# A change to a kernel

A Trainium2 kernel in raw Bass. Each change is traced through the code before it is run; then its result is given, and at the end why.

## The inputs

From the reference program:

~~~python
D_MODEL = 1024
BATCH = 1
SEQ = 1024
DEPTH = 2
CHUNK = 64
CONV_W = 4
EPS = 1e-6
F32 = jnp.float32
GDN_HEADS = 4
GDN_DK = 128
GDN_DV = 128
GDN_W = GDN_HEADS * GDN_DV
SSD_HEADS = 16
SSD_P = 64
SSD_N = 128
SSD_GROUPS = 2
SSD_W = SSD_HEADS * SSD_P
RET_HEADS = 4
RET_DK = 128
RET_DV = 128
RET_W = RET_HEADS * RET_DV
ROPE_BASE = 10000.0
MIX_W = GDN_W + SSD_W + RET_W
GDN_SIZES = [GDN_HEADS * GDN_DK, GDN_HEADS * GDN_DK, GDN_W, GDN_W, GDN_HEADS, GDN_HEADS]
SSD_SIZES = [SSD_W, SSD_GROUPS * SSD_N, SSD_GROUPS * SSD_N, SSD_W, SSD_HEADS]
RET_SIZES = [RET_HEADS * RET_DK, RET_HEADS * RET_DK, RET_W, RET_W]
IN_SIZES = GDN_SIZES + SSD_SIZES + RET_SIZES
N_IN = sum(IN_SIZES)
GDN_CONV_CH = 2 * GDN_HEADS * GDN_DK + GDN_W
SSD_CONV_CH = SSD_W + 2 * SSD_GROUPS * SSD_N
kernel_name = "hybrid_gdn_ssd_retention_parallel_groups"
_drawn_inputs = setup_inputs
def setup_inputs(seed: int = 0) -> dict:
    key = jax.random.key(seed)
    ks = jax.random.split(key, 16)
    nrm = jax.random.normal
    def inv_softplus_dt(k, shape):
        dt = jnp.exp(jax.random.uniform(k, shape, F32, np.log(1e-3), np.log(1e-1)))
        return dt + jnp.log(-jnp.expm1(-dt))
    return {
        "x": nrm(ks[0], (BATCH, SEQ, D_MODEL), F32),
        "pre_norm": 1.0 + 0.05 * nrm(ks[1], (DEPTH, D_MODEL), F32),
        "post_norm": 1.0 + 0.05 * nrm(ks[2], (DEPTH, D_MODEL), F32),
        "w_in": nrm(ks[3], (DEPTH, D_MODEL, N_IN), F32) * D_MODEL ** -0.5,
        "gdn_conv": nrm(ks[4], (DEPTH, CONV_W, GDN_CONV_CH), F32) * CONV_W ** -0.5,
        "gdn_A_log": jnp.log(jax.random.uniform(ks[5], (DEPTH, GDN_HEADS), F32, 1.0, 16.0)),
        "gdn_dt_bias": inv_softplus_dt(ks[6], (DEPTH, GDN_HEADS)),
        "gdn_norm": 1.0 + 0.05 * nrm(ks[7], (DEPTH, GDN_DV), F32),
        "ssd_conv": nrm(ks[8], (DEPTH, CONV_W, SSD_CONV_CH), F32) * CONV_W ** -0.5,
        "ssd_conv_b": 0.02 * nrm(ks[9], (DEPTH, SSD_CONV_CH), F32),
        "ssd_A_log": jnp.log(jax.random.uniform(ks[10], (DEPTH, SSD_HEADS), F32, 1.0, 16.0)),
        "ssd_dt_bias": inv_softplus_dt(ks[11], (DEPTH, SSD_HEADS)),
        "ssd_D": 1.0 + 0.1 * nrm(ks[12], (DEPTH, SSD_HEADS), F32),
        "ssd_norm": 1.0 + 0.05 * nrm(ks[13], (DEPTH, SSD_W), F32),
        "ret_norm": 1.0 + 0.05 * nrm(ks[14], (DEPTH, RET_DV), F32),
        "w_out": nrm(ks[15], (DEPTH, MIX_W, D_MODEL), F32) * MIX_W ** -0.5,
    }
def setup_inputs(seed=0):
    import zlib
    import numpy as np
    out = dict(_drawn_inputs(seed))
    spreads = {}
    factors = {'gdn_norm': 2.947, 'ret_norm': 3.054, 'ssd_conv_b': 3.076}
    for name, (base, spread) in spreads.items():
        noise = np.random.default_rng([zlib.crc32(name.encode()), seed]).standard_normal(out[name].shape)
        drawn = base * np.exp(spread * noise) if base else spread * noise
        out[name] = __import__('jax').numpy.asarray(drawn.astype(out[name].dtype))
    for name, factor in factors.items():
        out[name] = (out[name] * factor).astype(out[name].dtype)
    return out
~~~

## The kernel

This version passes the check below. Parts that the changes do not touch are left out, as marked.

~~~python
from contextlib import ExitStack
import numpy as np
import concourse.bass as bass
from concourse import mybir
ALU = mybir.AluOpType
ACT = mybir.ActivationFunctionType
F32 = mybir.dt.float32
F32R = mybir.dt.float32r
P = 128
D, SEQ, DEPTH = 1024, 1024, 2
HALF = 512
NT = HALF // P
KD = D // P
PARTS = DEPTH * SEQ // HALF
EPS = 1e-6
GH, SH, RH = 4, 16, 4
SG, SP = 2, 64
HG = SH // SG
DK = 128
NDEC = GH + SH
NSM = GH + NDEC
LEVELS = 7
TAPS = 4
GROUPS = 4
PC = 256
N_GDN_PC, N_GZ, N_BC, N_SZ, N_SX, N_RET = 6, 2, 2, 2, 2, 8
PIECES = ([("gz", 0)] + [("gdn", i) for i in range(4)] + [("gz", 1)] + [("gdn", i) for i in range(4, N_GDN_PC)]
# ... lines 28 to 30 left out
AT = {piece: i for i, piece in enumerate(PIECES)}
W_RING = 2
Q = KD
SBUF = 224 * 1024 - 1
UNITS = D // PC
SLOTS = 2
MIX_BANKS = (2, 3, 4, 5, 6)
LAM = [1.0 - 2.0 ** (-5.0 - h) for h in range(RH)]
C_ID, C_UP, C_LOW, C_ONE, C_PW = 0, 128, 256, 384, 512
C_PW2 = C_PW + 8
C_ZERO = C_PW2 + 8
C_LEV = C_ZERO + 4
C_DM = C_LEV + LEVELS * 128
C_QD = C_DM + RH * 128
C_KD = C_QD + RH * 128
C_END = C_KD + RH
ROPE = NT * (DK // 2 + DK)
Q_CONV, Q_BIAS, Q_PRE, Q_MIX = 0, 96, 108, 116
Q_END = Q_MIX + 16
R_A, R_DT, R_D, R_END = 0, NDEC, 2 * NDEC, 2 * NDEC + SH
def constants():
    c = np.zeros((P, C_END), np.float32)
    r = np.arange(P)
    c[:, C_ID:C_ID + P] = np.eye(P)
    c[:, C_UP:C_UP + P] = r[:, None] <= r[None, :]
    c[:, C_LOW:C_LOW + P] = r[:, None] > r[None, :]
    c[:, C_ONE:C_ONE + P] = 1.0
    for k in range(LEVELS):
        b = 1 << k
        same = (r[:, None] // (2 * b)) == (r[None, :] // (2 * b))
        upper = same & (r[:, None] // b % 2 == 0) & (r[None, :] // b % 2 == 1)
# ... lines 62 to 70 left out
    half = DK // 2
# ... lines 72 to 108 left out
def front_steps():
    out = []
    def add(step, *needs):
        out.append((step, needs))
# ... lines 113 to 120 left out
    for p in range(PARTS):
        for i, piece in enumerate(PIECES):
            for half in range(2):
# ... lines 124 to 148 left out
                        add(("small_turn", p))
                    if (i, half, q) == (2, 0, 3):
                        add(("small2", p))
                if (i, half) == (0, 1):
                    add(("small", p))
    return out
def make_plan():
    mix = [s for p in range(PARTS) for s in mixing_steps(p)]
    front = front_steps()
    plan, at, outs, tail = [], {}, [], []
    clock = {"pe": 0, "act": 0, "dve": 0, "pool": 0, "port": 0, "dma": 0, "table": None}
    def run(engine, work, *after, shared=False):
        begin = max([clock[engine], clock["port"] if shared else 0] + [at.get(e, 0) for e in after])
        clock[engine] = begin + work
        if shared:
            clock["port"] = begin + work - 100
        return clock[engine] + 60
    def act(work, *after, table=None):
        if table and table != clock["table"]:
            clock["table"] = table
            work += TABLE
        return run("act", work, *after)
    def dma(work, *after):
        return run("dma", work, *after) + 1700
    def load_piece(n, after=()):
        for half in range(2):
            at["w_in", n, half] = dma(MB if n // len(PIECES) % 2 else MB // 2, *after)
    def needs(step):
# ... lines 177 to 196 left out
        if k == "split_out":
            return [("raw", out_no(step))]
        if k in ("gdn_decay", "gdn_turn"):
            return [("small2", p) if k == "gdn_decay" else ("silu", 24 * p + 3 * r[0] + 2)]
        if k == "gdn_x0":
            return [("xt", p, r[0])]
        if k == "gdn_p":
# ... lines 204 to 222 left out
        if k == "x_turn":
            return [("silu", 24 * p + 19 + 4 * r[0])]
        if k == "ssd_l":
            return [("xt_ssd", p, *r)]
        if k == "ssd_exp":
            return [("ssd_diff", p, *r)]
        if k == "ssd_mask":
# ... lines 230 to 253 left out
    def play(step):
        k, p = step[:2]
        r = step[2:]
        after = needs(step)
        pe = lambda w: run("pe", w, *after, "banks")
        dve = lambda w, *e: run("dve", w, *e)
        both = lambda w, *e: run("dve", w, *e, shared=True)
        pool = lambda w, *e: run("pool", w, *e, shared=True)
        def mark(name, time):
            at[name] = time
        def put(name, time, engine, work):
            at["_"] = time
            at[name] = run(engine, work, "_")
# ... lines 267 to 286 left out
            mark("n", act(470, "n", table="exp"))
            mark(("small_turn", p), dve(4200, "n"))
        elif k == "small2":
            mark("n", pe(600))
            mark(("small2", p), act(620, "n", table="exp"))
        elif k == "proj":
            i, half, q = r
            n = len(PIECES) * p + i
            end = pe(SLICE)
# ... lines 296 to 331 left out
                    at["unit", u + 1] = dma(MB // 2, "n")
            mark(("acc", p, r[2]) if r[0] == GROUPS - 1 and r[1] == UNITS - 1 else "n", dve(640, "n"))
        elif k == "gdn_decay":
            mark("n", pe(4 * TURN))
            mark("n", dve(640, "n"))
            mark("n", both(640, "n"))
            mark("n", act(600, "n", table="exp"))
            mark(("et", p, r[0]), pool(1290, "n"))
        elif k == "gdn_turn":
            mark("n", pe(12 * TURN))
            mark("n", act(1100, "n"))
# ... lines 343 to 379 left out
            mark("n", pe(LINE) + 100)
            mark(("gdn_oo", p, r[0]), pe(LINE) + 100)
            mark(("state", p, *r), dve(300, "n"))
        elif k == "gdn_fin1":
            mark("n", dve(650, *after))
            both(650, "n")
            mark(("gdn_squares", p, r[0]), act(600, "n"))
        elif k in ("gdn_fin2", "ret_fin2"):
# ... lines 388 to 403 left out
                mark("n", pe(4 * TURN) + 100)
                mark(("xt_ssd", p, r[0], c), act(500, "n"))
        elif k == "ssd_l":
            mark("n", pe(8 * TURN))
            mark("x", both(600))
            pool(1050, "x")
            mark("n", dve(1250, "n"))
            mark(("ssd_diff", p, *r), both(700, "n"))
        elif k == "ssd_exp":
            mark(("ssd_exp", p, *r), act(1060, *after, table="exp"))
        elif k == "ssd_mask":
            mark(("ssd_lg", p, *r), both(1200, *after))
        elif k == "ssd_y":
            g, c = r
            mark("z", pe(4 * LINE))
            mark("y", pe(8 * LINE))
            mark("w", pe(4 * LINE))
            dve(640, "z")
            both(700)
            mark("x", pool(1050))
# ... lines 424 to 467 left out
    done, smalls = {("small", -1)}, -1
# ... lines 469 to 472 left out
    def bank_due(step):
        tags = [tag for pool, tag in bank_uses(step) if pool == "mix"]
        times = []
        for j, tag in enumerate(tags):
            n = len(held) + j - len(MIX_BANKS)
            if 0 <= n < len(held):
                times.append(at.get(("emptied", held[n]), FAR) - 440 * j)
        return max(times, default=0)
    def emit(step):
        plan.append(step)
        at["banks"] = bank_due(step)
        play(step)
        done.add(step)
        for pool, tag in bank_uses(step):
            if pool == "mix":
                held.append(tag)
                if (step[0], tag[-1]) != ("gdn_turn", "v"):
                    at["emptied", tag] = clock["act" if emptied_by_act(step, tag) else "dve"] + 60
        if step[0] == "gdn_x0":
            at["emptied", ("gdn_turn", *step[1:], "v")] = clock["dve"] + 60
        if step[0] == "split_small":
            nonlocal smalls
            smalls = step[1]
        for chain, s in side_steps(step):
            sides[chain].append(s)
        if step[0] == "out" and step[4] == NT // 2 - 1:
            p, u = divmod(out_no(step) + 1, GROUPS * UNITS)
            if p % 2 == 0 and p < PARTS:
                sides["unit"].append(("split_out", p, *divmod(u, UNITS)))
        if step[0] == "mix_turn":
            outs.extend(("out", *step[1:3], u, tp) for u in range(UNITS) for tp in range(NT // 2))
    def known(step):
        k, p = step[:2]
        r = step[2:]
        need = {"gdn_turn": lambda: half_after(p, AT["gdn", (3 * r[0] + 2) // 2], (3 * r[0] + 2) % 2),
                "gdn_decay": lambda: ("small2", p),
                "split_out": lambda: ("small2", p) if r == (0, 0) else None,
                "gdn_p": lambda: ("gdn_fin1", p, r[0] - 1) if r[1] == 1 and r[0] else None,
                "gdn_fin1": lambda: ("proj", p, AT["gz", r[0] // 2], 1, Q - 1),
# ... lines 512 to 525 left out
        return need is None or need in done
    def due(step):
        return max([at.get(e, 0) for e in needs(step)] + [bank_due(step)])
    mix_at = front_at = apart = 0
    while mix_at < len(mix) or front_at < len(front) or outs or turns or any(sides.values()):
# ... lines 531 to 540 left out
        step = mix[mix_at] if mix_at < len(mix) and known(mix[mix_at]) else None
# ... lines 542 to 546 left out
        wait = due(step) - now if step else OUT_WAIT + 1
        late = not front_needs and due(front[front_at][0]) > now + LATE
        stuck = any(n and n[0] not in ("split", "rescale") for n in front_needs) or front_at == len(front)
        unit = outs[0] if outs and ("small", smalls) in done and (outs[0][1] % 2 or ("split_out", *outs[0][1:4]) in done) else None
        if unit and due(unit) <= now + NEAR and (late or stuck or wait > OUT_WAIT and apart >= APART):
            emit(outs.pop(0))
            apart = 0
# ... lines 554 to 557 left out
        elif front_needs and front_needs[0] and front_needs[0][0] in ("split", "rescale"):
# ... lines 559 to 565 left out
    return plan
def emptied_by_act(step, tag):
    k = step[0]
    return (k in ("small", "small2", "gdn_x0", "x_turn") or k == "gdn_p" and tag != step
            or (k, tag[-1]) in (("gdn_turn", "q"), ("gdn_s", "q"), ("bc_turn", 0), ("ret_turn", "k")))
def half_after(p, i, half):
    return ("proj", p, i + half, 1 - half, Q - 1)
OUT_WAIT = 2500
LATE = 1000
SPLIT_FROM = 7
APART = 10
NEAR = 300
FAR = 1e12
SLICE, LINE, TURN, UNIT, TABLE, MB = 705, 224, 109, 24 * 119, 1283, 3200
TAIL = (PARTS * GROUPS - 1) * UNITS
def out_no(step):
    return (step[1] * GROUPS + step[2]) * UNITS + step[3]
def unit_split_no(u):
    return u - GROUPS * UNITS * ((u // (GROUPS * UNITS) + 1) // 2)
def split_no(n):
    return n - len(PIECES) * ((n // len(PIECES) + 1) // 2)
def loads_done(n):
    return sum(32 if m // len(PIECES) % 2 else 16 for m in range(n % W_RING, n + 1, W_RING))
def kept_done(n):
    return sum(32 for m in range(n % W_RING, n + 1, W_RING) if m // len(PIECES) % 2 == 0)
def slot_of(p, i, half):
    kind = PIECES[i][0]
    if kind == "gdn":
        return 10 * p + (2 * PIECES[i][1] + half) // 3
    if kind == "sx":
        return 10 * p + 4 + PIECES[i][1]
    if kind == "ret":
        return 10 * p + 6 + PIECES[i][1] // 2
    return None
def slot_reader(n):
    p, j = divmod(n, 10)
    if j < 4:
        return ("gdn_gram", p, j)
    if j < 6:
        return ("x_turn", p, j - 4)
    return ("ret_o", p, j - 6, NT - 1)
def gate_of(p, i):
    kind = PIECES[i][0]
    return {"gz": 4 * p, "sz": 4 * p + 1 + (PIECES[i][1] if kind == "sz" else 0), "ret": 4 * p + 3}.get(kind)
def frees(p, i, half):
    need = []
    n = slot_of(p, i, half)
    if n is not None and n >= SLOTS:
        need.append(slot_reader(n - SLOTS))
    g = gate_of(p, i)
    if g is not None and g >= 2:
        need.append(("mix_turn", (g - 2) // 4, (g - 2) % 4))
    if PIECES[i][0] == "bc" and p:
        need.append(("ssd_y", p - 1, SG - 1, NT - 1))
    return need
def no_state(step):
    return step[1] % 2 == 0 and step[3] == 0
def bank_uses(step):
    k = step[0]
    if k == "norm":
        return [("mix", (*step, j)) for j in range(2)]
    if k in ("small", "small_turn", "small2", "gdn_decay", "gdn_x0", "gdn_xx", "gdn_v"):
        return [("mix", step)]
    if k == "gdn_p":
        return [("mix", step)] + [("mix", (*step, "t"))] * (step[3] > 1)
# ... lines 631 to 645 left out
        return [("mix", (*step, j)) for j in range(2)]
    if k == "x_turn":
        return [("mix", (*step, c)) for c in range(NT)]
    if k == "ssd_l":
        return [("mix", (*step, j)) for j in range(2)]
    if k == "ssd_y":
        return [("mix", (*step, j)) for j in "zyw"]
    if k == "ret_turn":
# ... lines 654 to 659 left out
def hybrid_kernel(nc, x, w_in, w_small, w_out, cons, rope, pars, rows, post_norm, out):
# ... lines 661 to 668 left out
            counts[pool] += 1
    x1 = nc.dram_tensor("x_mid", (SEQ, D), F32, kind="Internal").ap()
    wo_split = nc.dram_tensor("wo_split", (GROUPS * UNITS, 2, P, 4 * PC), F32, kind="Internal").ap()
    w_split = nc.dram_tensor("w_split", (len(PIECES), 2, P, KD * PC), F32, kind="Internal").ap()
    with ExitStack() as ctx:
        def sb(name, *shape, dtype=F32):
            return ctx.enter_context(nc.sbuf_tensor(name, [P, *shape], dtype))
        def sem(name):
            return ctx.enter_context(nc.semaphore(name))
        ps = ctx.enter_context(nc.psum_tensor("ps", [P, 8, 512], F32))
        at = -(-(SBUF - nc.sbuf_bytes_remaining) // 32) * 32
# ... lines 680 to 685 left out
        con = sb("con", C_END)
# ... lines 687 to 705 left out
        dt = sb("dt", NT, NDEC)
        dg = sb("dg", NT, NDEC)
        dec = sb("dec", 3, NT, NDEC)
        cum = sb("cum", NT, NDEC)
        ss = sb("ss", 16)
        fss = sb("fss", NT)
        rs = sb("rs", 16)
# ... lines 713 to 717 left out
        et = sb("et", GH, NT, P)
# ... lines 719 to 723 left out
        flat = wk[:, :, :, :].rearrange("p a c n -> p (a c n)")
# ... lines 725 to 728 left out
        LGs = (flat[:, 4096:5120], flat[:, 5120:6144])
# ... lines 730 to 736 left out
        smT = flat[0:NSM, 2560:3072]
        small = flat[:, 3072:3072 + NT * NSM].rearrange("p (t n) -> p t n", t=NT)
        rot = raw[:, 0, 0:512]
        filled = [sem(f"filled{b}") for b in range(8)]
        emptied = [sem(f"emptied{b}") for b in range(8)]
        loaded = sem("consts_loaded")
        w_in_sem = [[sem(f"piece_loaded{i}_{j}") for j in range(2)] for i in range(W_RING)]
# ... lines 744 to 749 left out
        last_in = [sem(f"x_last_loaded{i}") for i in range(NT)]
        pars_in, later = sem("pars_loaded"), sem("later_consts_loaded")
        xf_in = sem("xf_loaded")
        x_stored = [sem(f"x_stored{t}") for t in range(NT)]
        rope_in, post_in = sem("rope_loaded"), sem("post_loaded")
        act_step, dve_step, pool_step = sem("act_step"), sem("dve_step"), sem("pool_step")
        names = ["nega_ready", "x_squares", "x_rstd", "x_normed", "sm_abs", "sm_exp", "sm_beta_exp", "sm_decays",
                 "conv_begun", "conv_done", "silu_done", "gdn_k_squares", "gdn_sums", "gdn_rstd", "gdn_diff", "gdn_exp", "gdn_et", "gdn_xt", "gdn_kq", "o_gated",
                 "gdn_used", "o_squares", "o_mean", "o_rstd", "o_mixed", "ssd_diff", "ssd_exp", "ssd_lg", "ssd_xdt", "ssd_xw", "ssd_xd",
                 "ssd_state", "ssd_ygated", "ssd_squares", "ssd_chunk_squares", "ssd_mean", "ssd_rstd", "ssd_mixed", "ret_rot", "ret_sum", "ret_kd",
                 "gdn_state", "ret_state", "f_squares", "f_rstd", "f_done",
                 "states_clear", "w_hi_ready", "w_lo_ready", "wsm_hi_ready", "wsm_lo_ready",
                 "wo_hi_ready", "wo_lo_ready", "mix_hi"]
        S = {n: sem(n) for n in names}
        ident = con[:, C_ID:C_ID + P]
        upper = con[:, C_UP:C_UP + P]
        lower = con[:, C_LOW:C_LOW + P]
        ones = con[:, C_ONE:C_ONE + P]
        pw = con[:, C_PW:C_PW + 8]
        pw2 = con[:, C_PW2:C_PW2 + 8]
        def bank(tag):
            return ps[:, bank_of[tag], :]
        def bank4(tag, n=NT):
            return bank(tag).rearrange("p (c n) -> p c n", c=n)
        def wait_filled(eng, tag):
            eng.wait_ge(filled[bank_of[tag]], use_of[tag] + 1)
        def wait_emptied(eng, tag):
            eng.wait_ge(emptied[bank_of[tag]], use_of[tag] + 1)
        def empty(ins, tag):
            ins.then_inc(emptied[bank_of[tag]], 1)
        def over_rows(a, n=NT):
            return a.unsqueeze(1).broadcast_to([P, n, a.shape[1]])
        def over_cols(a, m=P):
            return a.unsqueeze(2).broadcast_to([P, a.shape[1], m])
# ... lines 784 to 797 left out
        where = {s: i for i, s in enumerate(plan)}
        units, loads = [], []
# ... lines 800 to 832 left out
        for p in range(PARTS):
            loads.append((where["mix_turn", p, 2], p, ("post", p)))
            loads.append((where["gdn_decay", p, 0], p, ("rope", p)))
        loads.append((-3, PARTS, ("later", 0)))
        loads.sort()
        block = ctx.enter_context(nc.Block())
        def ssd_before(s):
            m = NT * (SG * s[1] + s[2]) + s[3] - 1
            return ("ssd_y", m // (NT * SG), m // NT % SG, m % NT)
        def slot_wait(eng, n):
            if n is None or n < SLOTS:
                return
            r = slot_reader(n - SLOTS)
            if r[0] == "gdn_gram":
                wait_filled(eng, (*r, 1))
                eng.wait_ge(S["gdn_kq"], GH * r[1] + r[2] + 1)
            elif r[0] == "x_turn":
                wait_filled(eng, (*r, NT - 1))
            else:
                wait_filled(eng, r)
        def gate_wait(eng, G):
            if G >= 2:
                wait_filled(eng, ("mix_turn", (G - 2) // 4, (G - 2) % 4, NT - 1))
        def x_rows(p, t):
            r = (p % 2) * HALF + t * P
            return (x if p < 2 else x1)[r:r + P, :]
        def tail_parts(u):
            at = (slice(None), u // 2, slice(u % 2 * 4 * PC, (u % 2 + 1) * 4 * PC))
            return w_hi[at], w_lo[at]
        def kept_units(n):
            return sum(units[m][0] == "out" and units[m][1] % 2 == 0 for m in range(n % 2, n + 1, 2))
        @block.sync
        def _(sp):
            for _, n, key in loads:
# ... lines 867 to 893 left out
                    if p:
                        sp.wait_ge(S["ret_sum"], 2 * RH * p)
                    sp.dma_start(rp[:], rope[p % 2]).then_inc(rope_in, 16)
                elif kind == "store":
                    t = key[2]
                    sp.wait_ge(S["f_done"], NT * p + t + 1)
                    r = (p % 2) * HALF + t * P
# ... lines 901 to 949 left out
        def loaded_unit(eng, u):
            n = unit_no[u]
            eng.wait_ge(wo_in[n % 2], 16 * (n // 2 + 1))
        def wsm_parts(p):
            r, n = unit_no["small", p] % 2, KD * NSM
            return wo[:, r, 0:n], wo_parts[:, r, 0:n], wo_parts[:, r, n:2 * n]
        @block.tensor
        def _(pe):
            last_use = {}
            def opened(tag):
                if use_of[tag]:
                    pe.wait_ge(emptied[bank_of[tag]], use_of[tag])
                return bank(tag)
            def close(ins, tag):
                ins.then_inc(filled[bank_of[tag]], 1)
            def mm(o, a, b, start=True, stop=True):
                return nc.tensor.matmul(o, a, b, start=start, stop=stop)
            def turn(o, a):
                return nc.tensor.transpose(o, a, ident)
            pe.wait_ge(loaded, 16)
            for s in plan:
# ... lines 971 to 995 left out
                elif k == "small2":
                    pe.wait_ge(S["sm_decays"], p + 1)
                    b = opened(s)
                    n = NT * NDEC
                    for j, m in enumerate((upper, lower, ones)):
                        i = mm(b[:, j * n:(j + 1) * n], m, dg[:].rearrange("p t n -> p (t n)"))
                    close(i, s)
                elif k == "proj":
# ... lines 1004 to 1055 left out
                            mm(o, m_hi, lo[:, kk, :], False, False)
                            i = mm(o, m_lo, hi[:, kk, :], False, kk == 3)
                    close(i, s)
                elif k == "gdn_decay":
                    h = s[2]
                    wait_emptied(pe, ("small2", p))
                    b = opened(s)
                    for c in range(NT):
                        i = turn(b[:, c * P:(c + 1) * P], cum[:, c, h:h + 1].broadcast_to([P, P]))
                    close(i, s)
                elif k == "gdn_turn":
                    h = s[2]
                    n = 10 * p + h
                    pe.wait_ge(S["silu_done"], 24 * p + 3 * h + 3)
                    for name in "kqv":
                        j = "qkv".index(name)
# ... lines 1072 to 1147 left out
                elif k == "mix_turn":
                    G = 4 * p + s[2]
# ... lines 1150 to 1172 left out
                elif k == "x_turn":
# ... lines 1174 to 1176 left out
                    for c in range(NT):
                        tag = (*s, c)
                        b = opened(tag)
                        for j in range(4):
                            i = turn(b[:, j * P:(j + 1) * P], slot[:, n % SLOTS, j * HALF + c * P:j * HALF + (c + 1) * P])
                        close(i, tag)
                elif k == "ssd_l":
                    g, c = s[2:]
                    for j in range(2):
                        tag = (*s, j)
                        b = opened(tag)
                        for hh in range(4):
                            h = GH + HG * g + 4 * j + hh
                            i = turn(b[:, hh * P:(hh + 1) * P], cum[:, c, h:h + 1].broadcast_to([P, P]))
                        close(i, tag)
                elif k == "ssd_y":
                    g, c = s[2:]
# ... lines 1194 to 1204 left out
                    LG = LGs[m % 2]
# ... lines 1206 to 1254 left out
        def _(dve):
            n_step = [0]
            def chain(ins):
                n_step[0] += 1
                ins.then_inc(dve_step, 1)
                dve.wait_ge(dve_step, n_step[0])
            tt, ts, stt = nc.vector.tensor_tensor, nc.vector.tensor_scalar, nc.vector.scalar_tensor_tensor
            def clear_states():
                nc.vector.memset(st_s[:].rearrange("p a b -> p (a b)"), 0.0).then_inc(S["states_clear"], 1)
            def mean_eps(src, dst, width, name):
                ts(dst, src, 1.0 / width, EPS, ALU.mult, ALU.add).then_inc(S[name], 1)
            def masked_gram(m, c):
                dve.wait_ge(S["ssd_exp"], m + 1)
                L3 = LGs[m % 2].rearrange("p (h n) -> p h n", h=HG)
                tt(L3, L3, over_rows(gT[:, c, :], HG), ALU.mult).then_inc(S["ssd_lg"], 1)
# ... lines 1270 to 1274 left out
            for s in plan:
# ... lines 1276 to 1363 left out
                        dve.sem_inc(S["ret_rot"], 1)
                elif k == "gdn_decay":
                    h = s[2]
                    wait_filled(dve, s)
                    empty(tt(et[:, h], bank4(s), over_cols(cum[:, :, h]), ALU.subtract), s)
                    wait_emptied(dve, s)
                    ts(et[:, h], et[:, h], 0.0, None, ALU.min).then_inc(S["gdn_diff"], 1)
                elif k == "gdn_turn":
                    h = s[2]
                    n = GH * p + h
# ... lines 1374 to 1386 left out
                    chain(nc.vector.tensor_reduce(gss[:, 4:8], junk[:, 0, :].rearrange("p (c n) -> p c n", c=NT),
                                                  mybir.AxisListType.X, ALU.add))
                    ts(gss[:, 4:8], gss[:, 4:8], EPS, None, ALU.add).then_inc(S["gdn_sums"], 1)
                    tag = (*s, "k")
                    empty(tt(kdc, bank4(tag), over_cols(dec[:, 1, :, h]), ALU.mult), tag)
                elif k == "gdn_gram":
                    h = s[2]
                    n = GH * p + h
                    own = sc[:, n % 2]
                    if n == 0:
                        dve.wait_ge(later, 16 * DEPTH)
                    dve.wait_ge(S["gdn_et"], n + 1)
                    tag = (*s, 0)
                    wait_filled(dve, tag)
                    for c in range(NT):
# ... lines 1402 to 1533 left out
                elif k == "ssd_y":
                    g, c = s[2:]
                    m = NT * (SG * p + g) + c
                    G = 4 * p + 1 + g
# ... lines 1538 to 1565 left out
                elif k == "ssd_l":
# ... lines 1567 to 1573 left out
                        dve.wait_ge(S["ssd_xw"], m - 1)
                        wait_filled(dve, (*ssd_before(ssd_before(s)), "y"))
                    tt(v8(xdt[m % 2]), v8(xt[:, c, :]), per_head(dt[:, c, heads]), ALU.mult).then_inc(S["ssd_xdt"], 1)
                    for j in range(2):
                        tag = (*s, j)
                        wait_filled(dve, tag)
                        own = slice(GH + HG * g + 4 * j, GH + HG * g + 4 * j + 4)
                        empty(tt(LGs[m % 2][:, j * 512:(j + 1) * 512].rearrange("p (h n) -> p h n", h=4), bank4(tag),
                                 over_cols(cum[:, c, own]), ALU.subtract), tag)
                    wait_emptied(dve, tag)
                    ts(LGs[m % 2], LGs[m % 2], 0.0, None, ALU.min).then_inc(S["ssd_diff"], 1)
                elif k == "ssd_mask":
                    g, c = s[2:]
# ... lines 1587 to 1620 left out
        def _(act):
            A = nc.scalar.activation
            n_step = [0]
            def chain(ins):
                n_step[0] += 1
                ins.then_inc(act_step, 1)
                act.wait_ge(act_step, n_step[0])
            silu_at = None
            junk_read = []
            def square_into_junk(read_by):
                if junk_read:
                    act.wait_ge(*junk_read.pop())
                junk_read.append(read_by)
# ... lines 1634 to 1637 left out
            for s in plan:
# ... lines 1639 to 1645 left out
                    A(junk[:].rearrange("p a b -> p (a b)"), x_tile(n), ACT.Square, accum_out=xss[:, 2 * (n % 2):2 * (n % 2) + 1]).then_inc(S["x_squares"], 1)
# ... lines 1647 to 1649 left out
                    A(x_tile(n), x_tile(n), ACT.Copy, scale=xrs[:, n % 2:n % 2 + 1]).then_inc(S["x_normed"], 1)
# ... lines 1651 to 1690 left out
                elif k == "split_small":
                    loaded_unit(act, ("small", p))
                    w, _, hi = wsm_parts(p)
                    A(hi, w, ACT.Copy).then_inc(S["wsm_hi_ready"], 1)
                elif k == "small2":
                    wait_filled(act, s)
                    A(cum[:].rearrange("p t n -> p (t n)"), bank(s)[:, 0:NT * NDEC], ACT.Copy)
                    empty(A(dec[:].rearrange("p j t n -> p (j t n)"), bank(s)[:, 0:3 * NT * NDEC], ACT.Exp), s)
                elif k == "proj" and s[4] == Q - 1:
                    i, half = s[2], s[3]
                    tag = s[:4]
# ... lines 1702 to 1726 left out
                    elif kind in ("gz", "sz"):
                        j = PIECES[i][-1]
                        G = gate_of(p, i)
# ... lines 1730 to 1732 left out
                    elif PIECES[i][1] % 2:
                        h = PIECES[i][1] // 2
                        G = gate_of(p, i)
# ... lines 1736 to 1799 left out
                elif k == "ssd_exp":
                    g, c = s[2:]
                    m = NT * (SG * p + g) + c
                    LG = LGs[m % 2]
                    act.wait_ge(S["ssd_diff"], m + 1)
                    A(LG, LG, ACT.Exp).then_inc(S["ssd_exp"], 1)
                elif k == "ssd_norm1":
                    n = SG * p + s[2]
                    G = 4 * p + 1 + s[2]
# ... lines 1809 to 1815 left out
                elif k == "ssd_norm3":
                    n = SG * p + s[2]
                    G = 4 * p + 1 + s[2]
# ... lines 1819 to 1844 left out
        def _(pool):
            tt, ts = nc.gpsimd.tensor_tensor, nc.gpsimd.tensor_scalar
            n_step = [0]
            def chain(ins):
                n_step[0] += 1
                ins.then_inc(pool_step, 1)
                pool.wait_ge(pool_step, n_step[0])
            pool.wait_ge(loaded, 16)
            for s in plan:
                k, p = s[0], s[1]
                if k == "scale":
# ... lines 1856 to 1859 left out
                    if n > 1:
                        pool.wait_ge(S["x_normed"], n - 1)
                    tt(xrs[:, r:r + 1], xss[:, 2 * r + 1:2 * r + 2], pw[:, 0:1], ALU.pow).then_inc(S["x_rstd"], 1)
                elif k == "gdn_decay":
                    h = s[2]
                    pool.wait_ge(S["gdn_exp"], GH * p + h + 1)
                    tt(et[:, h], et[:, h], over_rows(upper), ALU.mult).then_inc(S["gdn_et"], 1)
                elif k == "gdn_turn":
                    n = GH * p + s[2]
                    pool.wait_ge(S["gdn_sums"], n + 1)
                    if n:
                        wait_emptied(pool, ("gdn_turn", (n - 1) // GH, (n - 1) % GH, "v"))
# ... lines 1872 to 1881 left out
                    nc.gpsimd.tensor_copy(qr.rearrange("p c n -> p (c n)"), own[:, 0:HALF]).then_inc(S["gdn_kq"], 1)
# ... lines 1883 to 1934 left out
def kernel(**inputs):
# ... lines 1936 to 1939 left out
    at = np.cumsum([0, 512, 512, 512, 512, 4, 4, 1024, 256, 256, 1024, 16, 512, 512, 512, 512])
# ... lines 1941 to 1972 left out
    args = [nc.dram_tensor(k, v.shape, mybir.dt.from_np(v.dtype), kind="ExternalInput").ap() for k, v in arrays.items()]
    out = nc.dram_tensor("out_0", (SEQ, D), F32, kind="ExternalOutput").ap()
# ... lines 1975 to 1978 left out
~~~

## The check

Each version is built for the chip and then run in the instruction-level simulator with its race detector on. The run must end, and the outputs must be finite and agree with the reference within bounds. A version can fail by a data race, a semaphore race, a deadlock, NaN or inf, wrong values, a read of memory that it has not written, or a refusal by the build. The simulator fills memory that was never written with NaN and refuses most reads of bytes that still belong to an earlier tile.

## Change 1, to the kernel above

~~~diff
--- before.py
+++ after.py
@@ -36,7 +36,7 @@
 SLOTS = 2
 MIX_BANKS = (2, 3, 4, 5, 6)
 LAM = [1.0 - 2.0 ** (-5.0 - h) for h in range(RH)]
-C_ID, C_UP, C_LOW, C_ONE, C_PW = 0, 128, 256, 384, 512
+C_ID, C_UP, C_HIDE, C_ONE, C_PW = 0, 128, 256, 384, 512
 C_PW2 = C_PW + 8
 C_ZERO = C_PW2 + 8
 C_LEV = C_ZERO + 4
@@ -53,7 +53,7 @@
     r = np.arange(P)
     c[:, C_ID:C_ID + P] = np.eye(P)
     c[:, C_UP:C_UP + P] = r[:, None] <= r[None, :]
-    c[:, C_LOW:C_LOW + P] = r[:, None] > r[None, :]
+    c[:, C_HIDE:C_HIDE + P] = np.where(r[:, None] > r[None, :], -1e30, 0.0)
     c[:, C_ONE:C_ONE + P] = 1.0
     for k in range(LEVELS):
         b = 1 << k
@@ -149,6 +149,8 @@
                         add(("small_turn", p))
                     if (i, half, q) == (2, 0, 3):
                         add(("small2", p))
+                    if (i, half, q) == (2, 0, 6):
+                        add(("cum_turn", p))
                 if (i, half) == (0, 1):
                     add(("small", p))
     return out
@@ -197,7 +199,9 @@
         if k == "split_out":
             return [("raw", out_no(step))]
         if k in ("gdn_decay", "gdn_turn"):
-            return [("small2", p) if k == "gdn_decay" else ("silu", 24 * p + 3 * r[0] + 2)]
+            return [("et_in", p) if k == "gdn_decay" else ("silu", 24 * p + 3 * r[0] + 2)]
+        if k == "cum_turn":
+            return [("small2", p)]
         if k == "gdn_x0":
             return [("xt", p, r[0])]
         if k == "gdn_p":
@@ -223,7 +227,7 @@
         if k == "x_turn":
             return [("silu", 24 * p + 19 + 4 * r[0])]
         if k == "ssd_l":
-            return [("xt_ssd", p, *r)]
+            return [("xt_ssd", p, *r), ("lg_in", p, *r)]
         if k == "ssd_exp":
             return [("ssd_diff", p, *r)]
         if k == "ssd_mask":
@@ -287,8 +291,15 @@
             mark("n", act(470, "n", table="exp"))
             mark(("small_turn", p), dve(4200, "n"))
         elif k == "small2":
-            mark("n", pe(600))
+            mark("n", pe(500))
+            mark("n", act(250, "n"))
+            mark("n", dve(250, "n"))
             mark(("small2", p), act(620, "n", table="exp"))
+        elif k == "cum_turn":
+            mark("n", pe(TURN))
+            mark("n", act(350, "n"))
+            mark("n", dma(100, "n"))
+            mark(("et_in", p), dma(MB, "n"))
         elif k == "proj":
             i, half, q = r
             n = len(PIECES) * p + i
@@ -332,11 +343,8 @@
                     at["unit", u + 1] = dma(MB // 2, "n")
             mark(("acc", p, r[2]) if r[0] == GROUPS - 1 and r[1] == UNITS - 1 else "n", dve(640, "n"))
         elif k == "gdn_decay":
-            mark("n", pe(4 * TURN))
-            mark("n", dve(640, "n"))
-            mark("n", both(640, "n"))
-            mark("n", act(600, "n", table="exp"))
-            mark(("et", p, r[0]), pool(1290, "n"))
+            mark("n", dve(1040, *after))
+            mark(("et", p, r[0]), act(600, "n", table="exp"))
         elif k == "gdn_turn":
             mark("n", pe(12 * TURN))
             mark("n", act(1100, "n"))
@@ -380,6 +388,9 @@
             mark("n", pe(LINE) + 100)
             mark(("gdn_oo", p, r[0]), pe(LINE) + 100)
             mark(("state", p, *r), dve(300, "n"))
+            if r == (GH - 1, NT - 1):
+                for c in range(2):
+                    at["lg_in", p, 0, c] = dma(MB // 2, ("gdn_oo", p, r[0]))
         elif k == "gdn_fin1":
             mark("n", dve(650, *after))
             both(650, "n")
@@ -404,10 +415,9 @@
                 mark("n", pe(4 * TURN) + 100)
                 mark(("xt_ssd", p, r[0], c), act(500, "n"))
         elif k == "ssd_l":
-            mark("n", pe(8 * TURN))
-            mark("x", both(600))
+            mark("x", both(600, *after))
             pool(1050, "x")
-            mark("n", dve(1250, "n"))
+            mark("n", dve(1250))
             mark(("ssd_diff", p, *r), both(700, "n"))
         elif k == "ssd_exp":
             mark(("ssd_exp", p, *r), act(1060, *after, table="exp"))
@@ -417,6 +427,8 @@
             g, c = r
             mark("z", pe(4 * LINE))
             mark("y", pe(8 * LINE))
+            if NT * g + c + 2 < NT * SG:
+                at["lg_in", p, (NT * g + c + 2) // NT, (c + 2) % NT] = dma(MB // 2, "y")
             mark("w", pe(4 * LINE))
             dve(640, "z")
             both(700)
@@ -505,7 +517,7 @@
         k, p = step[:2]
         r = step[2:]
         need = {"gdn_turn": lambda: half_after(p, AT["gdn", (3 * r[0] + 2) // 2], (3 * r[0] + 2) % 2),
-                "gdn_decay": lambda: ("small2", p),
+                "gdn_decay": lambda: ("cum_turn", p),
                 "split_out": lambda: ("small2", p) if r == (0, 0) else None,
                 "gdn_p": lambda: ("gdn_fin1", p, r[0] - 1) if r[1] == 1 and r[0] else None,
                 "gdn_fin1": lambda: ("proj", p, AT["gz", r[0] // 2], 1, Q - 1),
@@ -566,7 +578,7 @@
     return plan
 def emptied_by_act(step, tag):
     k = step[0]
-    return (k in ("small", "small2", "gdn_x0", "x_turn") or k == "gdn_p" and tag != step
+    return (k in ("small", "small2", "cum_turn", "gdn_x0", "x_turn") or k == "gdn_p" and tag != step
             or (k, tag[-1]) in (("gdn_turn", "q"), ("gdn_s", "q"), ("bc_turn", 0), ("ret_turn", "k")))
 def half_after(p, i, half):
     return ("proj", p, i + half, 1 - half, Q - 1)
@@ -624,7 +636,7 @@
     k = step[0]
     if k == "norm":
         return [("mix", (*step, j)) for j in range(2)]
-    if k in ("small", "small_turn", "small2", "gdn_decay", "gdn_x0", "gdn_xx", "gdn_v"):
+    if k in ("small", "small_turn", "small2", "cum_turn", "gdn_x0", "gdn_xx", "gdn_v"):
         return [("mix", step)]
     if k == "gdn_p":
         return [("mix", step)] + [("mix", (*step, "t"))] * (step[3] > 1)
@@ -646,8 +658,6 @@
         return [("mix", (*step, j)) for j in range(2)]
     if k == "x_turn":
         return [("mix", (*step, c)) for c in range(NT)]
-    if k == "ssd_l":
-        return [("mix", (*step, j)) for j in range(2)]
     if k == "ssd_y":
         return [("mix", (*step, j)) for j in "zyw"]
     if k == "ret_turn":
@@ -669,6 +679,7 @@
             counts[pool] += 1
     x1 = nc.dram_tensor("x_mid", (SEQ, D), F32, kind="Internal").ap()
     wo_split = nc.dram_tensor("wo_split", (GROUPS * UNITS, 2, P, 4 * PC), F32, kind="Internal").ap()
+    cum_rows = nc.dram_tensor("cum_rows", (PARTS, NT * NDEC, P), F32, kind="Internal").ap()
     w_split = nc.dram_tensor("w_split", (len(PIECES), 2, P, KD * PC), F32, kind="Internal").ap()
     with ExitStack() as ctx:
         def sb(name, *shape, dtype=F32):
@@ -706,7 +717,7 @@
         dt = sb("dt", NT, NDEC)
         dg = sb("dg", NT, NDEC)
         dec = sb("dec", 3, NT, NDEC)
-        cum = sb("cum", NT, NDEC)
+        cum = sb("cum", NT * NDEC)
         ss = sb("ss", 16)
         fss = sb("fss", NT)
         rs = sb("rs", 16)
@@ -737,6 +748,9 @@
         smT = flat[0:NSM, 2560:3072]
         small = flat[:, 3072:3072 + NT * NSM].rearrange("p (t n) -> p t n", t=NT)
         rot = raw[:, 0, 0:512]
+        cum_t = flat[0:NT * NDEC, 2560:2560 + P]
+        cum_g = cum[:, 0:GH * NT].rearrange("p (h c) -> p h c", h=GH)
+        cum_s = cum[:, GH * NT:].rearrange("p (c n) -> p c n", c=NT)
         filled = [sem(f"filled{b}") for b in range(8)]
         emptied = [sem(f"emptied{b}") for b in range(8)]
         loaded = sem("consts_loaded")
@@ -750,11 +764,13 @@
         last_in = [sem(f"x_last_loaded{i}") for i in range(NT)]
         pars_in, later = sem("pars_loaded"), sem("later_consts_loaded")
         xf_in = sem("xf_loaded")
+        cum_stored, et_in = sem("cum_rows_stored"), sem("gdn_rows_loaded")
+        lg_in = [sem(f"ssd_rows_loaded{i}") for i in range(2)]
         x_stored = [sem(f"x_stored{t}") for t in range(NT)]
         rope_in, post_in = sem("rope_loaded"), sem("post_loaded")
         act_step, dve_step, pool_step = sem("act_step"), sem("dve_step"), sem("pool_step")
-        names = ["nega_ready", "x_squares", "x_rstd", "x_normed", "sm_abs", "sm_exp", "sm_beta_exp", "sm_decays",
-                 "conv_begun", "conv_done", "silu_done", "gdn_k_squares", "gdn_sums", "gdn_rstd", "gdn_diff", "gdn_exp", "gdn_et", "gdn_xt", "gdn_kq", "o_gated",
+        names = ["nega_ready", "x_squares", "x_rstd", "x_normed", "sm_abs", "sm_exp", "sm_beta_exp", "sm_decays", "cum_ready", "suffix_ready",
+                 "conv_begun", "conv_done", "silu_done", "gdn_k_squares", "gdn_sums", "gdn_rstd", "gdn_diff", "gdn_exp", "gdn_xt", "gdn_kq", "o_gated",
                  "gdn_used", "o_squares", "o_mean", "o_rstd", "o_mixed", "ssd_diff", "ssd_exp", "ssd_lg", "ssd_xdt", "ssd_xw", "ssd_xd",
                  "ssd_state", "ssd_ygated", "ssd_squares", "ssd_chunk_squares", "ssd_mean", "ssd_rstd", "ssd_mixed", "ret_rot", "ret_sum", "ret_kd",
                  "gdn_state", "ret_state", "f_squares", "f_rstd", "f_done",
@@ -763,7 +779,7 @@
         S = {n: sem(n) for n in names}
         ident = con[:, C_ID:C_ID + P]
         upper = con[:, C_UP:C_UP + P]
-        lower = con[:, C_LOW:C_LOW + P]
+        hide = con[:, C_HIDE:C_HIDE + P]
         ones = con[:, C_ONE:C_ONE + P]
         pw = con[:, C_PW:C_PW + 8]
         pw2 = con[:, C_PW2:C_PW2 + 8]
@@ -833,6 +849,12 @@
         for p in range(PARTS):
             loads.append((where["mix_turn", p, 2], p, ("post", p)))
             loads.append((where["gdn_decay", p, 0], p, ("rope", p)))
+            loads.append((where["cum_turn", p], p, ("cum_store", p)))
+            loads.append((max(where["cum_turn", p], where["ssd_y", p - 1, SG - 1, NT - 1] if p else 0), p, ("et_rows", p)))
+            for g in range(SG):
+                for c in range(NT):
+                    m = NT * g + c
+                    loads.append((where[("ssd_y", p, (m - 2) // NT, (m - 2) % NT) if m >= 2 else ("gdn_o", p, GH - 1, NT - 1)], m, ("lg_rows", p, g, c)))
         loads.append((-3, PARTS, ("later", 0)))
         loads.sort()
         block = ctx.enter_context(nc.Block())
@@ -894,6 +916,26 @@
                     if p:
                         sp.wait_ge(S["ret_sum"], 2 * RH * p)
                     sp.dma_start(rp[:], rope[p % 2]).then_inc(rope_in, 16)
+                elif kind == "cum_store":
+                    wait_emptied(sp, ("cum_turn", p))
+                    sp.dma_start(cum_rows[p], cum_t).then_inc(cum_stored, 16)
+                elif kind == "et_rows":
+                    sp.wait_ge(cum_stored, 16 * (p + 1))
+                    if p:
+                        wait_filled(sp, ("ssd_y", p - 1, SG - 1, NT - 1, "w"))
+                        sp.wait_ge(S["ssd_ygated"], NT * SG * p)
+                    sp.dma_start(et[:].rearrange("p h c n -> p (h c n)"),
+                                 cum_rows[p, 0:NT * GH, :].rearrange("r n -> (r n)").partition_broadcast(P)).then_inc(et_in, 16)
+                elif kind == "lg_rows":
+                    g, c = key[2:]
+                    if n >= 2:
+                        wait_filled(sp, ("ssd_y", p, (n - 2) // NT, (n - 2) % NT, "y"))
+                    else:
+                        wait_filled(sp, ("gdn_oo", p, GH - 1))
+                        if n == 0:
+                            sp.wait_ge(cum_stored, 16 * (p + 1))
+                    r0 = NT * GH + SH * c + HG * g
+                    sp.dma_start(LGs[n % 2], cum_rows[p, r0:r0 + HG, :].rearrange("r n -> (r n)").partition_broadcast(P)).then_inc(lg_in[n % 2], 16)
                 elif kind == "store":
                     t = key[2]
                     sp.wait_ge(S["f_done"], NT * p + t + 1)
@@ -997,7 +1039,7 @@
                     pe.wait_ge(S["sm_decays"], p + 1)
                     b = opened(s)
                     n = NT * NDEC
-                    for j, m in enumerate((upper, lower, ones)):
+                    for j, m in enumerate((upper, ones)):
                         i = mm(b[:, j * n:(j + 1) * n], m, dg[:].rearrange("p t n -> p (t n)"))
                     close(i, s)
                 elif k == "proj":
@@ -1056,13 +1098,10 @@
                             mm(o, m_hi, lo[:, kk, :], False, False)
                             i = mm(o, m_lo, hi[:, kk, :], False, kk == 3)
                     close(i, s)
-                elif k == "gdn_decay":
-                    h = s[2]
+                elif k == "cum_turn":
                     wait_emptied(pe, ("small2", p))
                     b = opened(s)
-                    for c in range(NT):
-                        i = turn(b[:, c * P:(c + 1) * P], cum[:, c, h:h + 1].broadcast_to([P, P]))
-                    close(i, s)
+                    close(turn(b[0:NT * NDEC, 0:P], cum[:]), s)
                 elif k == "gdn_turn":
                     h = s[2]
                     n = 10 * p + h
@@ -1179,15 +1218,6 @@
                         b = opened(tag)
                         for j in range(4):
                             i = turn(b[:, j * P:(j + 1) * P], slot[:, n % SLOTS, j * HALF + c * P:j * HALF + (c + 1) * P])
-                        close(i, tag)
-                elif k == "ssd_l":
-                    g, c = s[2:]
-                    for j in range(2):
-                        tag = (*s, j)
-                        b = opened(tag)
-                        for hh in range(4):
-                            h = GH + HG * g + 4 * j + hh
-                            i = turn(b[:, hh * P:(hh + 1) * P], cum[:, c, h:h + 1].broadcast_to([P, P]))
                         close(i, tag)
                 elif k == "ssd_y":
                     g, c = s[2:]
@@ -1364,10 +1394,18 @@
                         dve.sem_inc(S["ret_rot"], 1)
                 elif k == "gdn_decay":
                     h = s[2]
+                    dve.wait_ge(et_in, 16 * (p + 1))
+                    wait_emptied(dve, ("small2", p))
+                    for c in range(NT):
+                        ins = stt(et[:, h, c, :], et[:, h, c, :], cum_g[:, h, c:c + 1], hide, ALU.subtract, ALU.add)
+                    ins.then_inc(S["gdn_diff"], 1)
+                elif k == "small2":
+                    n = NT * NDEC
+                    dve.wait_ge(S["cum_ready"], p + 1)
                     wait_filled(dve, s)
-                    empty(tt(et[:, h], bank4(s), over_cols(cum[:, :, h]), ALU.subtract), s)
-                    wait_emptied(dve, s)
-                    ts(et[:, h], et[:, h], 0.0, None, ALU.min).then_inc(S["gdn_diff"], 1)
+                    total = bank(s)[:, n:2 * n].rearrange("p (t n) -> p t n", t=NT)
+                    tt(dec[:, 1, :, 0:GH], total[:, :, 0:GH], cum_g.rearrange("p h c -> p c h"), ALU.subtract)
+                    tt(dec[:, 1, :, GH:], total[:, :, GH:], cum_s, ALU.subtract).then_inc(S["suffix_ready"], 1)
                 elif k == "gdn_turn":
                     h = s[2]
                     n = GH * p + h
@@ -1388,6 +1426,8 @@
                                                   mybir.AxisListType.X, ALU.add))
                     ts(gss[:, 4:8], gss[:, 4:8], EPS, None, ALU.add).then_inc(S["gdn_sums"], 1)
                     tag = (*s, "k")
+                    if h == 0:
+                        dve.wait_ge(cum_stored, 16 * (p + 1))
                     empty(tt(kdc, bank4(tag), over_cols(dec[:, 1, :, h]), ALU.mult), tag)
                 elif k == "gdn_gram":
                     h = s[2]
@@ -1395,7 +1435,7 @@
                     own = sc[:, n % 2]
                     if n == 0:
                         dve.wait_ge(later, 16 * DEPTH)
-                    dve.wait_ge(S["gdn_et"], n + 1)
+                    dve.wait_ge(S["gdn_exp"], n + 1)
                     tag = (*s, 0)
                     wait_filled(dve, tag)
                     for c in range(NT):
@@ -1574,13 +1614,9 @@
                         dve.wait_ge(S["ssd_xw"], m - 1)
                         wait_filled(dve, (*ssd_before(ssd_before(s)), "y"))
                     tt(v8(xdt[m % 2]), v8(xt[:, c, :]), per_head(dt[:, c, heads]), ALU.mult).then_inc(S["ssd_xdt"], 1)
-                    for j in range(2):
-                        tag = (*s, j)
-                        wait_filled(dve, tag)
-                        own = slice(GH + HG * g + 4 * j, GH + HG * g + 4 * j + 4)
-                        empty(tt(LGs[m % 2][:, j * 512:(j + 1) * 512].rearrange("p (h n) -> p h n", h=4), bank4(tag),
-                                 over_cols(cum[:, c, own]), ALU.subtract), tag)
-                    wait_emptied(dve, tag)
+                    dve.wait_ge(lg_in[m % 2], 16 * (m // 2 + 1))
+                    L3 = LGs[m % 2].rearrange("p (h n) -> p h n", h=HG)
+                    chain(tt(L3, L3, over_cols(cum_s[:, c, HG * g:HG * (g + 1)]), ALU.subtract))
                     ts(LGs[m % 2], LGs[m % 2], 0.0, None, ALU.min).then_inc(S["ssd_diff"], 1)
                 elif k == "ssd_mask":
                     g, c = s[2:]
@@ -1694,8 +1730,16 @@
                     A(hi, w, ACT.Copy).then_inc(S["wsm_hi_ready"], 1)
                 elif k == "small2":
                     wait_filled(act, s)
-                    A(cum[:].rearrange("p t n -> p (t n)"), bank(s)[:, 0:NT * NDEC], ACT.Copy)
-                    empty(A(dec[:].rearrange("p j t n -> p (j t n)"), bank(s)[:, 0:3 * NT * NDEC], ACT.Exp), s)
+                    n = NT * NDEC
+                    sums = bank(s)[:, 0:n].rearrange("p (t n) -> p t n", t=NT)
+                    A(cum_g, sums[:, :, 0:GH].rearrange("p c h -> p h c"), ACT.Copy)
+                    A(cum_s, sums[:, :, GH:], ACT.Copy).then_inc(S["cum_ready"], 1)
+                    A(dec[:, 0::2].rearrange("p j t n -> p j (t n)"), bank(s)[:, 0:2 * n].rearrange("p (j n) -> p j n", j=2), ACT.Exp)
+                    act.wait_ge(S["suffix_ready"], p + 1)
+                    empty(A(dec[:, 1], dec[:, 1], ACT.Exp), s)
+                elif k == "cum_turn":
+                    wait_filled(act, s)
+                    empty(A(cum_t, bank(s)[0:NT * NDEC, 0:P], ACT.Copy), s)
                 elif k == "proj" and s[4] == Q - 1:
                     i, half = s[2], s[3]
                     tag = s[:4]
@@ -1860,10 +1904,6 @@
                     if n > 1:
                         pool.wait_ge(S["x_normed"], n - 1)
                     tt(xrs[:, r:r + 1], xss[:, 2 * r + 1:2 * r + 2], pw[:, 0:1], ALU.pow).then_inc(S["x_rstd"], 1)
-                elif k == "gdn_decay":
-                    h = s[2]
-                    pool.wait_ge(S["gdn_exp"], GH * p + h + 1)
-                    tt(et[:, h], et[:, h], over_rows(upper), ALU.mult).then_inc(S["gdn_et"], 1)
                 elif k == "gdn_turn":
                     n = GH * p + s[2]
                     pool.wait_ge(S["gdn_sums"], n + 1)
~~~

### Trace

1. The hunks, in order.
- Constants: the `C_LOW` block becomes `C_HIDE`, −1e30 where row > column, else 0. Width stays 128.
- Plan: `("cum_turn", p)` enters at (2,0,6); `needs`, `known`, `play` follow it.
- Banks: `cum_turn` takes one mix bank, emptied by ACT. `gdn_decay` and `ssd_l` take none.
- Memory: DRAM `cum_rows` (2,... by PARTS=4) of 80×128. `cum` is flat, 80 columns. `cum_t` is `flat[0:80, 2560:2688]`.
- Semaphores: `cum_stored`, `et_in`, `lg_in[2]`, `cum_ready`, `suffix_ready` are new. `gdn_et` goes.
- SP: `cum_store`, `et_rows`, `lg_rows`.
- PE: two sums in `small2`, one transpose in `cum_turn`.
- DVE: new `gdn_decay`, `small2`, `ssd_l` bodies, and a `cum_stored` wait before `kdc`.
- ACT: new `small2` and `cum_turn`. Pool loses its mask multiply.

2. Correction to step 1: the DRAM shape is (PARTS, 80, 128), with PARTS = 2·1024/512 = 4. Each part has its own rows, so no store overwrites rows that a load still reads.

3. Layout. ACT writes `cum_g` as h·4+c in columns 0..15, and `cum_s` as 16 + 16c + n. The transpose gives [80,128]. `et_rows` takes rows 0:16, 2048 values in h, c, n order, which is `et`'s order. For `lg_rows`, `r0 = 16 + 16c + 8g`; at g=1, c=3 it is 72, ending at 80. LG takes 8·128 = 1024. All sizes match.

4. Suffix arithmetic. `upper` gives the inclusive sum and `ones` the total. The old `lower` product was the sum over rows above the current one, which is total − cum. DVE writes that into `dec[:, 1]`. `dec[:, 0::2]` takes exp of cum and of total, so j=2 is still the total. The three planes hold the old meanings.

5. Does dropping `ts(..., 0.0, ..., ALU.min)` in the GDN branch let exp overflow? `et[j, i]` is cum_i − cum_j − 1e30·(j>i). For j ≤ i the difference is at most about 0, because the decays are negative. For j > i the large positive difference vanishes in −1e30, and exp gives 0. This equals the old clamp followed by the `upper` mask. The SSD branch keeps its clamp, now behind `chain`.

6. `small2` across engines. PE closes the bank. ACT copies `cum_g`, then `cum_s` with `cum_ready`. DVE waits `cum_ready >= p + 1` and `filled`, then reads `bank(s)[:, 80:160]`. ACT waits `suffix_ready` before `A(dec[:, 1], dec[:, 1])`, which empties the bank. The waits are in one plan step and form no cycle. PE's `cum_turn` waits for that emptying, so `cum` is complete. DVE has one PSUM input per instruction, which is legal. Writes to `dec` planes 0,2 and 1 are disjoint.

7. Within the same step, can two engines read the bank at once? After `cum_ready`, ACT issues the Exp over `bank(s)[:, 0:160]` while DVE reads columns 80:160. Nothing orders these two. The Trainium skill's page on PSUM says that ScalarE and VectorE reads of one bank and quadrant at once raise a collision on the chip. Both are reads, so no bytes are in a write conflict. It counts as a hardware hazard; whether the simulator's detector reports two reads is not settled by the printed code. It stays open as the main risk.

8. `cum_t` bytes. `smT` starts at the same column on 24 partitions; `cum_t` takes 80. PE's read of `smT` precedes filled(small_turn), DVE's `sm_decays`, PE's `small2`, then ACT, so the overwrite is ordered. The later writer is guarded: at h == 0 DVE waits `cum_stored >= 16 * (p + 1)` before writing `kdc`. The `wk` alias lines are left out, so other names in partitions 24..79 cannot be listed. `gdn_turn(p, 0)` is known only after proj (2,1,7), which follows (2,0,6).

9. `cum_stored`. SP waits for emptied(cum_turn), stores, and `et_rows` waits 16(p+1). At equal position and n, "cum_store" sorts before "et_rows". For p=0 the wait is 16, for p=3 it is 64. The next part's store is issued after that wait, so no two increments overlap. For `lg_rows`, n=0 repeats the wait; n=1 sorts after n=0 at the same position and inherits it.

10. `et` overwritten by DMA. In part 0 there is no earlier reader. For p ≥ 1 SP waits for the last `ssd_y` bank "w" and for `ssd_ygated >= 8p`, so PE's and DVE's earlier work is finished. The count assumes one increment per chunk, 8 per part; the incrementing line is left out. `gdn_decay` on DVE waits `et_in >= 16(p+1)`, then incs `gdn_diff` on the last of four in-order instructions. ACT exponentiates and incs `gdn_exp`. `gdn_gram` waits `gdn_exp >= n + 1`, which replaces `gdn_et` exactly.

11. LG buffers. m=0 and 1 load after filled("gdn_oo", p, 3). m=2 loads into `LGs[0]` after bank "y" of m=0, the matmuls that read LG. m=7 follows m=5. DVE's global m waits `lg_in[m % 2] >= 16(m // 2 + 1)`: m=8, the first of part 1, waits 80 on `lg_in[0]`, whose four loads of part 0 gave 64. Load m+2 needs "y" of m, which needs DVE to be past its wait on m. Each semaphore has one load in flight. Which GDN operands share 4096:6144 is left out.

12. Cycles through SP. Every new load sits at the position of the step it waits on: `cum_turn`, `ssd_y(p−1)`, `gdn_o` or `ssd_y(m−2)`. The consumers lie later in the plan, so SP waits point backwards.

13. Removed blocks. DVE loses filled(gdn_decay) and filled(ssd_l). `xdt` was already written ahead of the ssd_l bank waits, under its own wait on "y" of m−2. The GDN `kdc` write still follows its own bank. Pool's lost wait on `gdn_exp` guarded only `et`; `gdn_turn` on Pool has its own `gdn_sums` wait.

14. Operand rules. The transpose has an fp32 [128,80] input and writes 80 partitions of one bank. DMA touches only SBUF and DRAM. Space is unchanged in SBUF, since `cum` keeps 80 columns. `gdn_decay`'s scalar is a [P,1] slice of `cum`, written before emptied(small2), on which DVE waits.

15. Weighing. Values, counts and load order all agree. The riskiest new access is the broadcast DMA into `et`, closed by the `ssd_ygated` wait together with bank "w". The double read in step 7 is the strongest reason for doubt and would appear as a bank conflict; a conflict hidden in the unseen aliases of `wk` is the second. The forecast is a pass, with a race as the alternative.

Verdict before the run: it passes the check (chance of passing: 68 in 100).

### Result

The version failed with a data race.

~~~text
PsumBankConflict: PSUM bank conflict (core 0): DVE READ(ps) and the earlier Activation READ(ps) both use PSUM bank 2, partitions 0-31, and nothing orders them: the earlier instruction is Activation instruction #43 and engine DVE is only synchronized with Activation instructions through #42.
Prior Instruction I-23915 : ACT Activation out=[dt.float32@dec_set:[[240, 128], [160, 2], [1, 80]]] in=[dt.float32@ps_set+1024:[[4096, 128], [1, 160]], 0, 1, 0] func=ActivationFunctionType.Exp 
Current Instruction I-18424 : DVE TensorTensor wait:S[filled2]>=3 out=[dt.float32@dec_set+80:[[240, 128], [20, 4], [1, 4]]] in=[dt.float32@ps_set+1104:[[4096, 128], [20, 4], [1, 4]], dt.float32@cum_set:[[80, 128], [1, 4], [4, 4]]] op=AluOpType.subtract 
~~~

## Trying a fix

Step 7 found it: Activation #43 is the two-plane `ACT.Exp`, while `cum_ready` covers only #42, the `cum_s` copy. DVE's first suffix subtraction therefore shares bank 2 with it. The increment must follow ACT's last bank read. The printed `cum_turn` bank has ACT as its sole reader.

~~~diff
--- before.py
+++ after.py
@@ -1734,6 +1734,6 @@
                     sums = bank(s)[:, 0:n].rearrange("p (t n) -> p t n", t=NT)
                     A(cum_g, sums[:, :, 0:GH].rearrange("p c h -> p h c"), ACT.Copy)
-                    A(cum_s, sums[:, :, GH:], ACT.Copy).then_inc(S["cum_ready"], 1)
-                    A(dec[:, 0::2].rearrange("p j t n -> p j (t n)"), bank(s)[:, 0:2 * n].rearrange("p (j n) -> p j n", j=2), ACT.Exp)
+                    A(cum_s, sums[:, :, GH:], ACT.Copy)
+                    A(dec[:, 0::2].rearrange("p j t n -> p j (t n)"), bank(s)[:, 0:2 * n].rearrange("p (j n) -> p j n", j=2), ACT.Exp).then_inc(S["cum_ready"], 1)
                     act.wait_ge(S["suffix_ready"], p + 1)
                     empty(A(dec[:, 1], dec[:, 1], ACT.Exp), s)
~~~

`cum_ready` still rises once per part, now after both copies and the bank `Exp`. DVE then reads alone, and ACT's last `Exp` waits `suffix_ready` and touches only SBUF, so the bank is released after every read. No cycle arises, since the moved increment needs nothing from DVE. Counts and space stay the same. The remaining risk is a hidden fault in the left-out `wk` aliases under `cum_t` or `LGs`, or in Pool's lost wait. Chance of passing: 70 in 100.

The patched version deadlocked.

~~~text
DeadlockException: Deadlock detected!
simulate(): machine quiescent with 7 timeline(s) still parked — deadlock:
  Core 0: DVE waits for SP, SP waits for DVE.
  Core 0: DVE is stuck at I-20484 (TensorCopy, kernel.py:1566): x_stored3 (Sem151) is 0 and must be >= 16. SP I-501 (DMACopy, kernel.py:943) would add 16, but SP is stuck at it; 3 more instructions would add to it.
  Core 0: SP is stuck at I-501 (DMACopy, kernel.py:943): f_done (Sem203) is 3 and must be >= 4. DVE I-20490 (TensorTensor, kernel.py:1655) would add 1, but comes 4 instructions after I-20484, where DVE is stuck; 12 more instructions would add to it.
  Core 0: PL is stuck at I-27305 (EventSemaphore, just before kernel.py:1938): ssd_xdt (Sem186) is 10 and must be >= 11. DVE I-20513 (TensorTensor, kernel.py:1616) would add 1, but comes 17 instructions after I-20484, where DVE is stuck; 21 more instructions would add to it.
[cut]
~~~

### A second try, on top of the first

The `PsumBankConflict` is gone; a deadlock that it hid now shows, though the message is cut. DVE stands before I-20484 for `x_stored3 >= 16`. SP's first store of that tile needs `f_done >= 4`; the value is 3, and DVE's I-20490 raises it only four instructions later. I-20484 is likely an `out` copy of part 1, planned ahead of part 0's last final step. The change sets this off through the times in `play` and the banks in `bank_uses`: they reorder the plan, and the printed choice of `unit` never asks for the earlier part's final steps. A repair must fix that order. Doing so before `return plan` serves every engine and SP, whichever list held the steps, and covers all later parts.

~~~diff
--- before.py
+++ after.py
@@ -576,4 +576,8 @@
             assert later, (mix[mix_at:mix_at + 1], front[front_at:front_at + 1], front_needs)
             clock["pe"] = max(now + 1, min(later))
+    for p in range(1, PARTS):
+        first = next(i for i, s in enumerate(plan) if s[:3] == ("out", p, 0))
+        rest = plan[first:]
+        plan[first:] = [s for s in rest if s[1] < p] + [s for s in rest if s[1] >= p]
     return plan
 def emptied_by_act(step, tag):
~~~

Every remaining step of an earlier part now precedes the next part's first `out`, so `f_done` reaches 4 before DVE asks for `x_stored3`. Relative order among the moved steps stays, and banks and load positions follow the finished plan. The risk is a left-out step whose second field is no part number, an order between moved and passed steps, or a race in the unseen aliases that neither run reached. Chance of passing: 62 in 100.

The patched version passed the check.

The run bears out both patches together; it was not run on a chip. The first patch cures the double read: the message did not return. It gives up the overlap of DVE's subtractions with ACT's bank `Exp`. The second removes the deadlock by moving steps after planning. It moves every remaining step with a smaller `s[1]`, while the message names only the increment of `f_done` as due earlier. That `s[1]` is a part number in every such step, and that the waiting `TensorCopy` belongs to an `out` step of part 1, rest on left-out lines. The printed choice of `unit` is another place to mend. No run tested the second patch alone.

## Why change 1 failed

The rule that decides the first fault comes from the Trainium skill's PSUM page and from the message: two engines on one bank and quadrant need an order, reads against reads included. Before the change only ACT read the bank of `small2`.

The second fault needs another rule. A wait can never end if the chain of waits behind its producer leads back to an increment that stands after that same wait in the waiting engine's own queue. DVE's wait for the store of a tile stood in its queue before its own increment of `f_done`, for which SP held that store. Neither of the two could then move. The compute engines walk the same `plan`, and SP's `loads` take their places from it, so the order in `plan` decides this.

A chip would likely be harmed by the first fault too: the page measured error 1004 and mostly wrong data for overlapping ACT and DVE reads. This kernel was not run there.

The trace in hindsight. Step 7 found the exact pair and wrote "Nothing orders these two". It then left the matter open because "no bytes are in a write conflict", and doubted that the detector reports two reads. The page it cites includes reads against reads. Step 6 listed both semaphores without placing the middle Exp between them: `cum_ready` precedes it and `suffix_ready` does not delay it.

Step 15 then called the `et` DMA, which has its waits, the riskiest new access, and forecast a pass in spite of an unordered pair present in every part.

Step 12 looked for cycles through SP in the new loads alone. The change also alters the times and banks from which `make_plan` orders all steps, and the store that was already there closed a cycle with DVE.

To carry over. When a change gives a second engine a read of a PSUM bank, list every access of the first engine to that bank, after the semaphore increment as well as before it. Two reads by different engines in one bank and quadrant need an order just as a write and a read do. When a change alters the times or banks from which a plan is made, check the old waits against the new order too.
